# Encoder layer step with two gated feed-forwards, mixed attention and modulation

A Trainium2 kernel in Tile, and a series of changes to it. Each change is traced through the code, then its result is given.

The kernel runs a gated feed-forward (`h1`), a mixing stage with two kinds of attention, and a second gated feed-forward (`h3`) over three token blocks. Matrices are cut into high and low float32r halves and multiplied with three products; the fast rounds use a Strassen-type scheme in `strassen`. Side work such as the modulation columns in `mod_all`, the operand sums in `combos` and the residual and normalisation in `between` sits in generators in `side`, and `step` advances the first one between products. Part of each feed-forward is traced under `manual_schedule`, where VectorE, ScalarE and TensorE issue in code order. PSUM is split into two `p2` slots, three `p1` slots and one `pc` slot, and much of the scratch in SBUF shares the five slots of tag `h`.

## The inputs

The reference program's inputs, by name, type and shape:

~~~text
x_prompt: float32 [1, 1024, 1024]
x_sample: float32 [1, 32, 1024]
cache_a_k: float32 [1, 1, 512, 8, 64]
cache_a_v: float32 [1, 1, 512, 8, 64]
cache_b_k: float32 [1, 1, 128, 2, 64]
cache_b_v: float32 [1, 1, 128, 2, 64]
c_prompt: float32 [1, 1024]
c_sample: float32 [1, 1024]
w_mod: float32 [1, 1024, 9216]
b_mod: float32 [1, 9216]
norm_gains: float32 [1, 6, 1024]
w1_gate: float32 [1, 1024, 2816]
w1_up: float32 [1, 1024, 2816]
w1_down: float32 [1, 2816, 1024]
w_in: float32 [1, 1024, 2304]
w_out: float32 [1, 1024, 1024]
group_gains: float32 [1, 1024]
rel_bias_a: float32 [1, 8, 257]
t5_bias_table: float32 [8, 32]
sinks_b: float32 [1, 8]
w2_gate: float32 [1, 1024, 2816]
w2_up: float32 [1, 1024, 2816]
w2_down: float32 [1, 2816, 1024]
~~~

## The kernel

This version passes the check below. Parts that the changes do not touch are left out, as marked.

~~~python
from contextlib import ExitStack
import concourse.bass as bass
import concourse.tile as tile
from concourse import mybir
from concourse._compat import with_exitstack
F32 = mybir.dt.float32
F32R = mybir.dt.float32r
I32 = mybir.dt.int32
AF = mybir.ActivationFunctionType
OP = mybir.AluOpType
AX = mybir.AxisListType
PSUM = bass.MemoryType.PSUM
DRAM = bass.MemoryType.DRAM
D = 1024
KT = D // 128
DFF = 2816
NF = DFF // 128
SEQ = 1024
DEC = 32
PAST = 512
WIN_B = 128
EPS = 1e-6
NEG = -1e30
TB = [(0, 384), (384, 384), (768, 288)]
SEGS = [[(0, 384, 0)], [(0, 384, 0)], [(0, 256, 0), (256, 288, 1)]]
# ... lines 26 to 30 left out
PACE = 2
FAST = 10
OUTSTEP = 6
ABREAST = 1
POOL_ADDS = (1, 2)
GN1 = 55
SC = (1, 3)
SCB = 1
JN = (1, 3)
JR = (1, 3)
JG = (1,)
JF = (3,)
FF = True
SQE = "ggvv"
EV = 5
GNP = (0,)
PB = (1, 1, 1)
XFIRST = True
XAT = 99
INORDER = True
START = "x02nw1y3"
LEAD = 2
LAST = 3
PLAIN = 6
FFN1 = {"ux": 3, "r": 4, "w": 4, "g": 6, "s": 11}
FFN2 = {"ux": 3, "g": 6, "s": 11, "r": 4, "w": 4}
MIX = {"w": 8, "r": 3, "g": 5, "s": 5, "m": 1}
MODS = [(("ux", 6), ("r", 2))] * 4
PRIME = 0
PFILL = 5
KEARLY = 1
KB = 0
SPLIT = "vav"
LEAD_B = 2
MANUAL = False
WAIT = 3
PREP = 3
STAGES = ((0, 34), (37, 54))
RATE = 1.0
INLINE = {mybir.EngineType.DVE, mybir.EngineType.Activation, mybir.EngineType.PE}
OUTS = (0,) * 13 + (1,) * 5
LAG = 0.5
KEEP = [(5, 6, 7), None, None]
@with_exitstack
def encoder_step(ctx: ExitStack, tc, x_prompt, x_sample, cache_a_k, cache_a_v, cache_b_k, cache_b_v,
# ... lines 76 to 80 left out
    consts = ctx.enter_context(tc.tile_pool(name="consts", bufs=1))
    upool = ctx.enter_context(tc.tile_pool(name="upool", bufs=1))
    hpool = ctx.enter_context(tc.tile_pool(name="hpool", bufs=5))
    small = ctx.enter_context(tc.tile_pool(name="small", bufs=4))
    ps2 = ctx.enter_context(tc.tile_pool(name="ps2", bufs=2, space=PSUM))
    ps1 = ctx.enter_context(tc.tile_pool(name="ps1", bufs=3, space=PSUM))
    psc = ctx.enter_context(tc.tile_pool(name="psc", bufs=1, space=PSUM))
    dram = ctx.enter_context(tc.tile_pool(name="dram", bufs=1, space=DRAM))
    phase, pools = ctx.enter_context(ExitStack()), {}
    def open_pools(name, **sizes):
        phase.close()
        pools.clear()
        for tag, bufs in sizes.items():
            pools[tag] = phase.enter_context(tc.tile_pool(name=name + tag, bufs=bufs, reuse_waits="tile"))
    def t_tile(tag, shape, name, dt=F32):
        return pools[tag].tile(shape, dt, name=name, tag=tag)
    def u_tile(tb, name, dt):
        if tb < 2:
            return upool.tile([128, KT, 384], dt, name=name, tag="u", bufs=6)
        return upool.tile([128, KT, 288], dt, name=name, tag="v", bufs=3)
    def g_tile(shape, name, dt=F32):
        return t_tile("g", shape, name, dt)
    def h_tile(shape, name, dt=F32):
        return hpool.tile(shape, dt, name=name, tag="h")
    def s_tile(shape, name, dt=F32):
        return t_tile("s", shape, name, dt)
    def p2(name, shape=(128, 2, 512)):
        return ps2.tile(list(shape), F32, name=name, tag="p2")
    def pc(name, shape=(128, 512)):
        return psc.tile(list(shape), F32, name=name, tag="pc")
    def p1(name, shape=(128, 512)):
        return ps1.tile(list(shape), F32, name=name, tag="p1")
# ... lines 113 to 116 left out
    def load_x(tb):
        t0, w = TB[tb]
        n = w // 128
        if tb < 2:
            X = upool.tile([128, 3, D], F32, name="X", tag="u", bufs=6)
        else:
            X = upool.tile([128, 2, D], F32, name="X2", tag="v", bufs=3)
# ... lines 124 to 129 left out
    XIN = {}
    if XFIRST:
        XIN[0] = load_x(0)
    jp = consts.tile([128, 128], I32, name="jp")
    ge.iota(jp, pattern=[[1, 128]], base=0, channel_multiplier=-1)
    ident = consts.tile([128, 128], F32, name="ident")
    ve.tensor_scalar(ident, jp, 0.0, None, op0=OP.is_equal)
    ones = consts.tile([128, 1], F32, name="ones")
# ... lines 138 to 148 left out
    cst = consts.tile([128, 128], F32, name="cst")
    ve.tensor_copy(cst, cp[:, :128])
    csil = consts.tile([128, KT, 32], F32, name="csil")
# ... lines 152 to 154 left out
    modT = consts.tile([128, 2, 72], F32, name="modT")
    acoef = consts.tile([128, 3, 2, KT], F32, name="acoef")
    gcoef = consts.tile([128, 3, 2, KT], F32, name="gcoef")
    def gain(i):
        return cst[:, 72 + 8 * i:80 + 8 * i]
    def mod_chunk(n):
# ... lines 161 to 180 left out
        cs = slice(4 * n, 4 * n + 4)
        ve.tensor_reduce(modT[:, :, cs], pt.rearrange("p b (g j) -> p j b g", g=4)[:, 0:2],
                         axis=AX.X, op=OP.add)
        coefs(4 * n, 4 * n + 4)
    def coefs(first, last):
        for seg in range(first // 8, (last + 7) // 8):
            lo, hi = max(first, 8 * seg), min(last, 8 * seg + 8)
            cs, ks, n = slice(lo, hi), slice(lo - 8 * seg, hi - 8 * seg), hi - lo
            ve.tensor_tensor(modT[:, :, cs], modT[:, :, cs],
                             cst[:, None, cs].to_broadcast([128, 2, n]), op=OP.add)
            sub, kind = divmod(seg, 3)
            if kind == 1:
                ve.scalar_tensor_tensor(acoef[:, sub, :, ks], modT[:, :, cs], 1.0,
                                        gain(2 * sub)[:, None, ks].to_broadcast([128, 2, n]),
                                        op0=OP.add, op1=OP.mult)
            elif kind == 2:
                ve.scalar_tensor_tensor(gcoef[:, sub, :, ks], modT[:, :, cs], 1.0 if sub == 1 else 0.5,
                                        gain(2 * sub + 1)[:, None, ks].to_broadcast([128, 2, n]),
                                        op0=OP.mult, op1=OP.mult)
    def mod_all(first, last):
        pieces = [(c0, g) for c0 in range(first, last, 3) for g in range(4)]
        tiles = {}
        def fetch(i):
            if i < len(pieces):
                c0, g = pieces[i]
                w = 128 * min(3, last - c0)
                r = tiles[i] = h_tile([128, 2, 384], "wma")[:, :, :w]
                dma.dma_start(r, w_mod[0, 256 * g:256 * (g + 1), 128 * c0:128 * c0 + w]
                              .rearrange("(k p) n -> p k n", p=128))
        fetch(0)
        for i, (c0, g) in enumerate(pieces):
            n = min(3, last - c0)
            if g == 0:
                acc = [s_tile([128, 384], "macc")[:, :128 * n] for _ in range(2)]
            fetch(i + 1)
            r = tiles.pop(i)
            for kk in range(2):
                k = 2 * g + kk
                for j in range(2):
                    c = csil[:, k, j:j + 1]
                    if k == 0:
                        ae.activation(acc[j], r[:, kk], AF.Copy, scale=c)
                    else:
                        ve.scalar_tensor_tensor(acc[j], r[:, kk], c, acc[j], op0=OP.mult, op1=OP.add)
                yield
            if g == 3:
                yield
                yield
                pt = pc("pmt", (128, 4, 128))[:, :n]
                for j in range(2):
                    if j:
                        pt = pc("pmt", (128, 4, 128))[:, :n]
                    for b in range(n):
                        te.transpose(pt[:, b, :], acc[j][:, 128 * b:128 * b + 128], ident)
                    yield
                    ve.tensor_reduce(modT[:, j, c0:c0 + n], pt, axis=AX.X, op=OP.add)
                coefs(c0, c0 + n)
                yield
    def mod_and_bias():
        bias = bias_rows()
        for _ in range(3):
            next(bias)
            yield
        for n, _ in enumerate(mod_all(16, 64)):
            if n % 4 == 3:
                next(bias, None)
            yield
        for _ in bias:
            yield
    ub = {}
    def bias_rows():
        ta = s_tile([8, 257], "ta")
        dma.dma_start(ta, rel_bias_a[0])
        ua = s_tile([8, 384], "ua")
        ve.memset(ua[:, 0:128], 0.0)
        ve.tensor_scalar(ua[:, 128:384], ta[:, 0:256], ta[:, 0:1], None, op0=OP.subtract)
        tt = s_tile([8, 32], "tt")
        dma.dma_start(tt, t5_bias_table)
        yield
        ubt = s_tile([8, 384], "ubt")
        for lo, hi, b in T5_RANGES:
            ve.tensor_copy(ubt[:, lo + 255:hi + 256], tt[:, b:b + 1].to_broadcast([8, hi - lo + 1]))
        ve.memset(ubt[:, 383:384], 0.0)
        rows = {}
        for kind, u in (("A", ua), ("B", ubt)):
            rows[kind] = dram.tile([8, 384], F32, name="rows_" + kind)
            dma.dma_start(rows[kind], u)
            ub[kind] = dram.tile([8, 128, 384], F32, name="skew_" + kind)
        yield
        for kind in "BA":
            for h in range(8):
                yield
                dma.dma_start(ub[kind][h], rows[kind][h:h + 1, :].to_broadcast([128, 384]))
                yield
        sk = consts.tile([128, 8], F32, name="sk")
        dma.dma_start(sk, bass.AP(tensor=sinks_b.tensor, offset=sinks_b.offset, ap=[[0, 128], [1, 8]]))
        sks = consts.tile([64, 4], F32, name="sks")
        for h in range(2):
            dma.dma_start(sks[32 * h:32 * h + 32], bass.AP(tensor=sinks_b.tensor, offset=sinks_b.offset + h,
                                                          ap=[[0, 32], [2, 4]]))
        nsk = consts.tile([128, 8], F32, name="nsk")
        ve.tensor_scalar(nsk, sk, -1.0, None, op0=OP.mult)
        ub["sk"], ub["sks"], ub["nsk"] = sk, sks, nsk
# ... lines 284 to 302 left out
    def split_cols(wm, c):
        return split_w(wm[0, :, 128 * c:128 * c + 128].rearrange("(k p) n -> p k n", p=128))
    def split_rows(wm, r):
        return split_w(wm[0, 128 * r:128 * r + 128, :].rearrange("p (k n) -> p k n", n=128))
    def split_vcols(wm, c0):
        out = []
        for h in range(2):
# ... lines 310 to 316 left out
    def mm3(ps, w, k, hi, lo, start, stop):
        te.matmul(ps, w[:, 0, k], hi, start=start, stop=False)
        te.matmul(ps, w[:, 0, k], lo, start=False, stop=False)
        te.matmul(ps, w[:, 1, k], hi, start=False, stop=stop)
    def rsqrt(v, n, m):
        y = small.tile([128, 4], F32, name="ry")
        t = small.tile([128, 4], F32, name="rt")
# ... lines 324 to 330 left out
    def token_cols(w):
        return [(c, min(128, w - c)) for c in range(0, w, 128)]
    def sumsq(src, kts, w, bank, ends, fold=True):
        n = len(kts) // 2
        pss = bank("pss")
# ... lines 336 to 363 left out
    def rstd_cols(pss, w, scale):
        cols = token_cols(w)
        v = small.tile([128, 4], F32, name="rv")
# ... lines 367 to 375 left out
    waits = [0]
    def mean_rstd(src, kts, w, scale, ends, bank=None):
        bank = bank or pc
        pss = yield from sumsq(src, kts, w, bank, ends)
        y = rstd_cols(pss, w, scale)
        for _ in range(waits[0]):
            yield
        pr = bank("pr")
        for j, (c0, m) in enumerate(token_cols(w)):
            te.matmul(pr[:, c0:c0 + m], y[:m, j:j + 1].to_broadcast([m, 128]), ident[:m, :m], start=True, stop=True)
        yield
        return pr
    def norm_h(x, tb, j, H, ahead=0):
        w = TB[tb][1]
        r = yield from mean_rstd(x, range(KT), w, 1.0 / D, JN)
        if tb < 2:
            halves = [pools["ux"].tile([128, 2, 4, 384], F32R, name="h", tag="ux") if (j, tb, q) == (0, 0, 0) else
                      upool.tile([128, 2, 4, 384], F32R, name="h", tag="u", bufs=6) for q in range(2)]
            hi, lo = [[halves[k // 4][:, e, k % 4, :] for k in range(KT)] for e in range(2)]
            H[tb] = hi, lo, halves
        else:
            vs = [u_tile(tb, name, F32R) for name in ("h_hi", "h_lo")]
            hi, lo = [[v[:, k, :] for k in range(KT)] for v in vs]
            H[tb] = hi, lo, None
        def scaled(c, gated):
            n = h_tile([128, 2, 384], "n")
            if gated:
                for q in range(2):
                    k = 2 * c + q
                    for a, b, st in SEGS[tb]:
                        ve.scalar_tensor_tensor(n[:, q, a:b], x[:, k, a:b], acoef[:, j, st, k:k + 1], r[:, a:b],
                                                op0=OP.mult, op1=OP.mult)
            else:
                ve.tensor_tensor(n[:, :, :w], x[:, 2 * c:2 * c + 2, :w],
                                 r[:, None, :w].to_broadcast([128, 2, w]), op=OP.mult)
            return n
        ns = [scaled(c, False) for c in range(ahead)]
        if ns:
            yield "ahead"
        for c in range(KT // 2):
            n = ns[c] if ns else scaled(c, True)
            yield
            for q in range(2):
                k = 2 * c + q
                for a, b, st in SEGS[tb]:
                    sh = modT[:, st, 24 * j + k:24 * j + k + 1]
                    z = n[:, q, a:b]
                    if ns:
                        ac = acoef[:, j, st, k:k + 1]
                        ae.activation(hi[k][:, a:b], z, AF.Identity, bias=sh, scale=ac)
                        ve.tensor_scalar(z, z, ac, sh, op0=OP.mult, op1=OP.add)
                        (ge if q else ve).tensor_tensor(lo[k][:, a:b], z, hi[k][:, a:b], op=OP.subtract)
                    else:
                        ae.activation(hi[k][:, a:b], z, AF.Identity, bias=sh)
                        if k % 4 < 3 or j == 2:
                            ve.scalar_tensor_tensor(lo[k][:, a:b], z, sh, hi[k][:, a:b], op0=OP.add, op1=OP.subtract)
                        else:
                            ae.activation(z, z, AF.Identity, bias=sh)
                            ge.tensor_tensor(lo[k][:, a:b], z, hi[k][:, a:b], op=OP.subtract)
            yield
    xs_dram = [[dram.tile([128, KT, TB[tb][1]], F32, name=f"xs{i}{tb}") for tb in range(3)] for i in range(3)]
    def resid(f, tb, j):
        w = TB[tb][1]
        r = yield from mean_rstd(f, range(KT), w, 1.0 / D, JR)
        for c in range(KT // 2):
            s = slice(2 * c, 2 * c + 2)
            x = h_tile([128, 2, 384], "xr")
            dma.dma_start(x[:, :, :w], xs_dram[j][tb][:, s, :])
            for k in (2 * c, 2 * c + 1):
                for a, b, st in SEGS[tb]:
                    ve.scalar_tensor_tensor(f[:, k, a:b], f[:, k, a:b], gcoef[:, j, st, k:k + 1], r[:, a:b],
                                            op0=OP.mult, op1=OP.mult)
            yield
            (ge if c in POOL_ADDS else ve).tensor_tensor(f[:, s, :], f[:, s, :], x[:, :, :w], op=OP.add)
            yield
    def token_tiles(tb):
        t0, w = TB[tb]
        return [(t0 + c, c, 128) for c in range(0, w - w % 128, 128)] + ([(SEQ, w - DEC, DEC)] if w % 128 else [])
    side, turn = [], [0]
    def step(n):
        for _ in range(n):
            while side:
                turn[0] += 1
                i = turn[0] % min(ABREAST, len(side))
                try:
                    next(side[i])
                    break
                except StopIteration:
                    side.pop(i)
    def finish():
        while side:
            step(1)
    done = set()
    def begin(key, gen, first=False):
        side.insert(0 if first else len(side), marked(key, gen))
    def marked(key, gen):
        yield from gen
        done.add(key)
    def need(key):
        while key not in done:
            step(1)
    def between(f, tb, j, H):
        yield from resid(f, tb, j)
        dma.dma_start(xs_dram[j + 1][tb], f)
        yield from norm_h(f, tb, j + 1, H)
    deferred = []
    def flush():
        while deferred:
            deferred.pop(0)()
    def pair_of(src, at=None):
        w = at if at is not None else t_tile("w", [128, 2, 4, 128], "w", F32R)
        ae.activation(w[:, 0], src, AF.Copy)
        deferred.append(lambda: ve.tensor_tensor(w[:, 1], src, w[:, 0], op=OP.subtract))
        return w[:, 0], w[:, 1]
    class Mat:
        def __init__(self, wm, gi):
            self.r = []
            for d in range(2):
                r = t_tile("r", [128, 4, 256], "raw")
                dma.dma_start(r, wm[0, 512 * d:512 * d + 512, 256 * gi:256 * gi + 256]
                              .rearrange("(k p) n -> p k n", p=128))
                self.r.append(r)
            self.a = {f"A{f + 1}{d + 1}": self.r[d][:, :, 128 * f:128 * f + 128] for f in range(2) for d in range(2)}
            self.done, self.places = {}, []
        def of(self, name):
            a = self.a
            if name not in a:
                x, y, op = {"S1": ("A21", "A22", OP.add), "S2": ("S1", "A11", OP.subtract),
                            "S3": ("A11", "A21", OP.subtract), "S4": ("A12", "S2", OP.subtract)}[name]
                x, y = self.of(x), self.of(y)
                a[name] = h_tile([128, 4, 128], "ws")
                ve.tensor_tensor(a[name], x, y, op=op)
            return a[name]
        def begin(self, name):
            if name not in self.done:
                self.done[name] = pair_of(self.of(name), self.places.pop(0) if self.places else None)
        def split(self, name):
            self.begin(name)
            flush()
            return self.done[name]
    class Rows:
        def __init__(self, wm, gi, whole):
            self.raw, self.w, self.whole = [], {}, {}
            for ff in (2 * gi, 2 * gi + 1):
# ... lines 520 to 524 left out
        def begin(self, q, hf):
            if (q, hf) not in self.w:
                at = self.whole[q][:, hf] if self.whole else None
                self.w[q, hf] = pair_of(self.raw[q][:, 4 * hf:4 * hf + 4], at)
    def product(ps, w, x, first, last):
        n = len(x[0])
        for k in range(n):
            for q, (a, b) in enumerate(((0, 0), (0, 1), (1, 0))):
                te.matmul(ps, w[a][:, k, :], x[b][k], start=first and k == 0 and q == 0,
                          stop=last and k == n - 1 and q == 2, skip_group_check=True)
    def combos(H, out, tags, parts):
        def u(tag, name):
            if tag == "ux":
                return pools["ux"].tile([128, 2, 4, 384], F32R, name=name, tag="ux")
            return upool.tile([128, 2, 4, 384], F32R, name=name, tag="u", bufs=6)
        t = out.setdefault("tiles", {})
        tags = dict(tags)
        def cut(name, s, v):
            o = t[name]
            ae.activation(o[:, 0, s, :], v, AF.Copy)
            deferred.append(lambda: ve.tensor_tensor(o[:, 1, s, :], v, o[:, 0, s, :], op=OP.subtract))
        def whole(x, s):
            z = h_tile([128, 2, 384], "z")
            ve.tensor_tensor(z, x[:, 0, s, :].bitcast(F32), x[:, 1, s, :].bitcast(F32), op=OP.add)
            return z
        def give(name):
            out[name] = [[t[name][:, e, k, :] for k in range(4)] for e in range(2)]
        steps = (slice(0, 2), slice(2, 4))
        if 0 in parts:
            for name in ("T3", "T1", "T2"):
                t[name] = u(tags[name], name.lower())
            for s in steps:
                z11 = whole(H[1][2][1], s)
                z10 = whole(H[1][2][0], s)
                z00 = whole(H[0][2][0], s)
                yield
                ve.tensor_tensor(z11, z11, z10, op=OP.subtract)
                yield
                cut("T3", s, z11)
                ve.tensor_tensor(z10, z10, z00, op=OP.subtract)
                yield
                cut("T1", s, z10)
                ve.tensor_tensor(z00, z00, z11, op=OP.add)
                yield
                cut("T2", s, z00)
                yield
            for name in ("T3", "T1", "T2"):
                give(name)
        if 1 in parts:
            t["T4"] = u(tags["T4"], "t4")
            for s in steps:
                z01 = whole(H[0][2][1], s)
                z2 = whole(t["T2"], s)
                yield
                ve.tensor_tensor(z01, z01, z2, op=OP.subtract)
                cut("T4", s, z01)
                yield
            give("T4")
    def rounds(key):
        both, n = (0, 1, 2), NF // 2
        if key == "h3":
            return [(g, (tb,)) for tb in both for g in range(LEAD)] + [(g, both) for g in range(LEAD, n)]
        return [(g, (0, 1)) for g in range(LAST)] + [(g, both) for g in range(LAST, n)] + \
            [(g, (2,)) for g in range(LAST)]
    def paces(key, r, what, blocks, n):
        if key == "h3" and len(blocks) == 1:
            return 6
        if r == 0 or len(blocks) == 1:
            return 5
        if key == "h1" and r < PLAIN:
            return (3 if len(blocks) == 2 else 2) if what == "g" else 1
        return int(what == "g" and (n not in (1, 4) or (key, r) == ("h1", PLAIN)))
    STRASSEN = [("A11", "B11", "a", 2), ("A12", "B21", "a", 2), ("S2", "T2", "b", 0), ("S1", "T1", "d", 0),
                ("S3", "T3", "b", 0), ("A22", "T4", "e", 2), ("A21", None, None, 2), ("S4", "B22", "d", 0)]
    def ffn(key, H, tags, F, facc, wg, wu, wd, key_out, after, behind):
        plan = rounds(key)
        begun = set()
        final = {tb: max(i for i, (g, t) in enumerate(plan) if tb in t) for tb in range(3)}
        T, sl, gs, loaded = {}, {}, {}, {}
        fast = {r for r, (g, t) in enumerate(plan) if len(t) == 3 and (key == "h3" or g >= PLAIN)}
        fixed = (min(fast), len(plan) - 1) if key == "h3" else (LAST, NF // 2)
        stages = []
        for r, (gi, blocks) in enumerate(plan):
            held = [stages.pop()] if r else []
            stages += [(r, "g"), *held, (r, "u"), (r, "d")]
        def load(i):
            if i >= len(stages) or stages[i] in loaded:
                return
            r, what = stages[i]
            gi, blocks = plan[r]
            if what == "d":
                loaded[r, what] = Rows(wd, gi, key == "h1" and len(blocks) == 1)
            else:
                loaded[r, what] = Mat((wg, wu)[what == "u"], gi)
        def ready(i, piece):
            if i >= len(stages):
                return
            load(i)
            m = loaded[stages[i]]
            if stages[i][1] == "d":
                m.begin(piece, 0)
            else:
                m.begin(("A11", "A12")[piece])
        def made(r, what, f, tb, src):
            w = TB[tb][1]
            if what == "g":
                if (r, f, tb) not in sl:
                    sl[r, f, tb] = s_tile([128, 384], "sl")[:, :w]
                ae.activation(sl[r, f, tb], src, AF.Silu)
                return
            v = sl[r, f, tb]
            g = gs[r, f, tb] = g_tile([128, 2, 384], "gg", F32R)
            ve.tensor_tensor(v, v, src, op=OP.mult)
            ae.activation(g[:, 0, :w], v, AF.Copy)
            deferred.append(lambda: ve.tensor_tensor(g[:, 1, :w], v, g[:, 0, :w], op=OP.subtract))
        def half(tb, d):
            return [e[4 * d:4 * d + 4] for e in H[tb][:2]]
        def plain(r, what, m, tbs, early):
# ... lines 643 to 646 left out
            for n, (f, tb) in enumerate(todo):
# ... lines 648 to 653 left out
                for d in range(2):
                    product(ps[:, :w], m.done[f"A{f + 1}{d + 1}"], half(tb, d), d == 0, d == 1)
                    if len(tbs) == 1 and f == 0:
                        m.begin(f"A2{d + 1}")
                    elif len(tbs) == 1:
                        early(d)
                if len(tbs) > 1:
                    k = n - f * len(tbs)
                    if k < 2:
                        early(k) if f else m.begin(f"A2{k + 1}")
                if last:
                    made(r, what, *last)
                flush()
                last = f, tb, ps[:, :w]
                step(paces(key, r, what, tbs, n))
            made(r, what, *last)
        def strassen(r, what, m, early):
            w, w2 = 384, TB[2][1]
            B = {"B11": half(0, 0), "B21": half(0, 1), "B22": half(1, 1)}
            banks, v = {}, {}
            def bank(name):
                if name not in banks:
                    if name in "01":
                        t = p2("g2")
                        banks["0"], banks["1"] = t[:, 0, :w2], t[:, 1, :w2]
                    else:
                        banks[name] = (pc if name == "e" else p1)("g" + name)[:, :w]
                return banks[name]
            def temp(name, f, tb):
                v[name] = s_tile([128, 384], "sl" if what == "g" else "ut")
                if what == "g":
                    sl[r, f, tb] = v[name]
                return v[name]
            def plus(out, b, x):
                ve.tensor_tensor(out, banks[b], v[x], op=OP.add)
            def after_product(name):
                if name == "A12":
                    made(r, what, 0, 0, banks["a"])
                elif name == "S2":
                    plus(temp("u", 0, 1), "b", "s")
                elif name == "S3":
                    plus(v["s"], "b", "s")
                    plus(temp("c", 1, 1), "d", "s")
                    made(r, what, 1, 1, v["c"])
                elif name == "A22":
                    plus(v["s"], "e", "s")
                    made(r, what, 1, 0, v["s"])
                elif name == "A21":
                    made(r, what, 0, 2, banks["0"])
                    made(r, what, 1, 2, banks["1"])
                elif name == "S4":
                    plus(v["u"], "d", "u")
                    made(r, what, 0, 1, v["u"])
            names = [x[0] for x in STRASSEN]
            for n, (name, x, at, blk2) in enumerate(STRASSEN):
# ... lines 709 to 712 left out
                if x:
                    product(bank(at), w_, B.get(x) or T[x], name in ("A11", "S2", "S1", "A22"), True)
                if blk2:
                    f, d = int(name[1]) - 1, int(name[2]) - 1
                    product(bank(str(f)), w_, half(2, d), name in ("A11", "A22"), True)
                if n == 0:
                    ae.activation(temp("s", 1, 0), banks["a"], AF.Copy)
# ... lines 720 to 723 left out
                if n:
                    after_product(names[n - 1])
                flush()
                if n < 5:
                    m.of(names[n + 3])
                step(paces(key, r, what, (0, 1, 2), n))
            after_product(names[-1])
        owns = {}
        def down(r, tb, m, mp):
            w = TB[tb][1]
            if mp == 0:
                owns[tb] = tb not in begun
                begun.add(tb)
                if owns[tb]:
                    F[tb] = facc(tb)
                if r == final[tb]:
                    if key_out != "y" or tb == 1:
                        finish()
                    owns[tb, "own"] = marked((key_out, tb), after(tb))
            ps = p2("dn")
            for s in range(2):
                k = 2 * mp + s
                for q in range(2):
                    g, (h, l) = gs[r, q, tb], m.w[q, k // 4]
                    te.matmul(ps[:, s, :w], h[:, k % 4, :], g[:, 0, :w], start=q == 0, stop=False)
                    te.matmul(ps[:, s, :w], h[:, k % 4, :], g[:, 1, :w], start=False, stop=False)
                    te.matmul(ps[:, s, :w], l[:, k % 4, :], g[:, 0, :w], start=False, stop=q == 1)
            o = F[tb][:, 2 * mp:2 * mp + 2, :]
            if owns[tb]:
                ae.activation(o, ps[:, :, :w], AF.Copy)
            else:
                ve.tensor_tensor(o, ps[:, :, :w], o, op=OP.add)
            if r == final[tb]:
                next(owns[tb, "own"])
            step(1 if key == "h3" or r not in fast or mp % 2 == 0 or tb == 2 else 0)
            if r == final[tb] and mp == KT // 2 - 1:
                side.append(owns[tb, "own"])
        load(0)
        yield
        load(1)
        yield
        if key == "h3":
            begin((key, 2), between(F2[2], 2, 1, H3))
        steady = ExitStack()
        for i, (r, what) in enumerate(stages):
            gi, blocks = plan[r]
            if key == "h1" and (r, what) == (0, "u"):
                continue
            if what != "d":
                for tb in blocks if r else ():
                    need((key, tb))
            if (r, what) == (min(fast), "g"):
                need((key, "T"))
                flush()
                if key == "h1":
                    begin((key, "T4"), combos(H, T, tags, (1,)), first=True)
            if (r, what) == (fixed[0], "g"):
                steady.enter_context(tc.manual_schedule(engines=INLINE))
            if (r, what) == (fixed[1], "u" if key == "h3" else "g"):
                flush()
                steady.close()
            load(i)
            m = loaded[r, what]
            if what == "d":
                load(i + 1)
                ending = any(r == final[tb] for tb in blocks)
                todo = [(tb, mp) for tb in blocks for mp in range(4)] if ending else \
                    [(tb, mp) for h in range(2) for tb in blocks for mp in (2 * h, 2 * h + 1)]
                for q in range(2):
                    m.begin(q, 0)
                for n, (tb, mp) in enumerate(todo):
                    flush()
                    if n < 2:
                        m.begin(n, 1)
                    if n >= len(todo) - 2:
                        ready(i + 1, n - len(todo) + 2)
                    down(r, tb, m, mp)
            elif key == "h1" and r == 0:
                mu = loaded[r, "u"]
                mu.places = wide() + [t_tile("r", [128, 2, 4, 128], "w", F32R)]
                for tb in blocks:
                    need((key, tb))
                    last = tb == blocks[-1]
                    plain(r, "g", m, [tb], lambda k: None)
                    plain(r, "u", mu, [tb], lambda k, last=last: last and ready(i + 2, k))
            elif r in fast:
                load(i + 1)
                for name in ("A11", "A12"):
                    m.begin(name)
                strassen(r, what, m, lambda k: ready(i + 1, k))
            else:
                load(i + 1)
                flush()
                if what == "g" and r == (PLAIN - 1 if key == "h1" else 2 * LEAD):
                    begin((key, "T"), combos(H, T, tags, (0,) if key == "h1" else (0, 1)), first=key == "h1")
                plain(r, what, m, blocks, lambda k: ready(i + 1, k))
            if what == "u" or key == "h1" and (r, what) == (0, "g"):
                behind(r, gi)
        flush()
    def wide():
        t = upool.tile([128, 3, 2, 4, 128], F32R, name="wu", tag="u", bufs=6)
        return [t[:, i] for i in range(3)]
    XT, H1 = [None] * 3, [None] * 3
    def transpose_x(tb, X, xs):
        xt = XT[tb] = u_tile(tb, "xt", F32)
        for i, (t, c0, n) in enumerate(token_tiles(tb)):
# ... lines 830 to 833 left out
            for hf in range(2):
                (ae.copy if hf else ve.tensor_copy)(xt[:, 4 * hf:4 * hf + 4, c0:c0 + n], pt[:, 4 * hf:4 * hf + 4, :n])
            yield
    def start(tb):
        if tb not in XIN:
            XIN[tb] = load_x(tb)
        yield from transpose_x(tb, *XIN[tb])
        yield from norm_h(XT[tb], tb, 0, H1, 0 if tb else 4)
        if tb == 2:
            for t in range(3):
                dma.dma_start(xs_dram[0][t], XT[t])
    F1 = [None] * 3
    H2, H3 = [None] * 3, [None] * 3
    def mod_rest(r, gi):
        if r == 0:
            in_order.close()
            begin("mod", mod_and_bias())
    ffn1 = ffn("h1", H1, (("T3", "ux"), ("T1", "u"), ("T2", "ux"), ("T4", "u")), F1, lambda tb: u_tile(tb, "facc", F32),
               w1_gate, w1_up, w1_down, "h2", lambda tb: between(F1[tb], tb, 0, H2), mod_rest)
    first = start(0)
    for o in START:
        if o == "x":
            next(first)
        elif o == "n":
            for said in first:
                if said == "ahead":
                    break
        elif o == "w":
            next(ffn1)
        elif o == "y":
            XIN[1] = load_x(1)
        else:
            mod_chunk(int(o))
    next(ffn1)
    for tb in range(3):
        begin(("h1", tb), start(tb) if tb else first)
    for _ in ffn1:
        pass
    def v_proj(ws, vt, vs):
        def piece(t, c0, n):
            tb = next(b for b in range(3) if t < sum(TB[b]) or b == 2)
            ps = p1("pv")
# ... lines 876 to 902 left out
    def run(gen):
        for _ in gen:
            pass
# ... lines 906 to 928 left out
    class TileA:
        def __init__(self, p, i):
            self.p, self.i = p, i
            self.k0 = max(0, i - 4)
            self.L = (i + 1 - self.k0) * 128
            self.P, self.PT = [None, None], [None, None]
        def pre(self):
            T = self.T = s_tile([128, 2, 128], "qz")
# ... lines 937 to 941 left out
        def qk(self, h):
            p, i, k0, L = self.p, self.i, self.k0, self.L
            KQ = kqa[p][0]
            bias = prep[("A", p)]["bias"]
            bw = min(L, 256)
            S = p2("S", (128, 1024))
# ... lines 948 to 954 left out
            nm = small.tile([128, 1], F32, name="nm")
            ve.tensor_reduce(nm, S[:, :L], axis=AX.X, op=OP.max, negate=True)
            den = small.tile([128, 1], F32, name="den")
            P = g_tile([128, 640], "P")
# ... lines 959 to 965 left out
        def tr(self, h):
            P, nt = self.P[h], self.L // 128
            PT = h_tile([128, 5, 128], "PT")
# ... lines 969 to 982 left out
    class TileB:
        def __init__(self, p, i):
            self.p, self.i = p, i
            self.k0 = max(0, i - 1)
            self.nt = i + 1 - self.k0
        def pre(self):
            q = qb[self.p][0][:, 128 * self.i:128 * self.i + 128]
            T = self.T = h_tile([128, 4, 128], "qs", F32R)
# ... lines 991 to 993 left out
        def qk(self, hh):
# ... lines 995 to 998 left out
            T = self.T
            bias = prep[("B", p)]["bias"]
            S = p2("Sb")
# ... lines 1002 to 1006 left out
            nm = small.tile([128, 2], F32, name="nmb")
            ve.tensor_reduce(nm, S[:, :, :L], axis=AX.X, op=OP.max, negate=True)
            ve.tensor_tensor(nm, nm, ub["nsk"][:, 2 * p:2 * p + 2], op=OP.min)
            es = small.tile([128, 2], F32, name="es")
            ve.tensor_tensor(es, nm, ub["sk"][:, 2 * p:2 * p + 2], op=OP.add)
            den = small.tile([128, 2], F32, name="denb")
            P = g_tile([128, 2, 256], "Pb")
# ... lines 1014 to 1024 left out
        def tr(self, hh):
# ... lines 1026 to 1032 left out
            PT = h_tile([128, 2, 2, 128], "PTb")
# ... lines 1034 to 1042 left out
    class TileS:
        def __init__(self, kind, p):
            self.kind, self.p = kind, p
            self.Lc = PAST if kind == "A" else WIN_B
        def qk(self, hh):
# ... lines 1048 to 1050 left out
            L = Lc + DEC
# ... lines 1052 to 1056 left out
            S = p2("Ss", (64, 1024))
# ... lines 1058 to 1063 left out
            nm = small.tile([64, 1], F32, name="nm")
            den = small.tile([64, 1], F32, name="den")
            ve.tensor_reduce(nm, S[:, :L], axis=AX.X, op=OP.max, negate=True)
            if sk is not None:
                es = small.tile([64, 1], F32, name="es")
# ... lines 1069 to 1071 left out
            P = g_tile([64, 544], "Ps")
# ... lines 1073 to 1078 left out
        def tr(self, hh):
# ... lines 1080 to 1087 left out
            PT = h_tile([128, 5, 64], "PTs")
# ... lines 1089 to 1095 left out
                def vsl(j, h, kn):
                    return (cv[:, j, 64 * h:64 * h + 64] if j < 4 else vs[:, vo + 64 * h:vo + 64 * h + 64])
            else:
                c = p // 2
                def vsl(j, h, kn):
                    return (cbv if j == 0 else kvbs[:, 128:256])[:kn, 64 * c:64 * c + 64]
# ... lines 1102 to 1105 left out
    def load_qb(p):
        return split_cols(w_in, 12 + p)
    def start_qb(p, w):
# ... lines 1109 to 1111 left out
        qs = pools["m"].tile([128, DEC], F32, name="qbs", bufs=2)
        qb[p] = (qt, qs)
        return qk_proj(w, qt, qs, 0.125)
    def flow_qb(p, w):
        piece = start_qb(p, w)
        for tb in range(3):
            yield from piece(tb)
    va = {}
    def load_va(g):
        return split_vcols(w_in, 1024 + 256 * g)
    def start_va(g, ws):
        vt = t_tile("w", [128, 8, 256], "vt", F32)
        vs = pools["m"].tile([32, 256], F32, name="vs", bufs=3)
        va[g] = (vt, vs)
        return v_proj(ws, vt, vs)
    def rows_va(g):
        vt, vs = va[g]
        cols = slice(256 * g, 256 * g + 256)
        dma.dma_start(nav_p[0, 0].rearrange("(k p) h d -> p k (h d)", p=128)[:, :, cols], vt[:, 4:8, :])
        dma.dma_start(nav_s[0, 0].rearrange("t h d -> t (h d)")[:, cols], vs)
# ... lines 1132 to 1138 left out
    def load_ka(p):
        return split_cols(w_in, 4 + p)
    def load_qa(p):
        return split_cols(w_in, p)
    def flow_ka(p, w):
        KQ = t_tile("w", [128, 2, 1024], "KQ", F32)
        KQs = pools["m"].tile([128, 2, DEC], F32, name="KQs", bufs=3)
# ... lines 1146 to 1149 left out
    def flow_qa(p, w):
        KQ, KQs = kqa[p]
        piece = qk_proj(w, KQ[:, 1, :], KQs[:, 1, :], 0.125)
        for tb in range(3):
            yield from piece(tb)
# ... lines 1155 to 1196 left out
    kvbs = pools["m"].tile([32, 256], F32, name="vs", bufs=3)
    kv_piece, q0_piece, v0_piece = v_proj(wkv, kvb, kvbs), start_qb(0, wq0), start_va(0, wv0)
    KBANK = p1 if KB else pc
    KBc = pools["m"].tile([128, 2, 128], F32, name="KBc", bufs=1)
    KB2s = pools["m"].tile([128, 2, DEC], F32, name="KB2s", bufs=1)
    cbv = pools["m"].tile([128, 128], F32, name="cbv", bufs=1)
# ... lines 1203 to 1227 left out
    def rows_b():
        dma.dma_start(nbk_p[0, 0].rearrange("t h d -> t (h d)"), kvb[:, 7, 0:128])
        dma.dma_start(nbv_p[0, 0].rearrange("t h d -> t (h d)"), kvb[:, 7, 128:256])
        dma.dma_start(nbk_s[0, 0].rearrange("t h d -> t (h d)"), kvbs[:, 0:128])
        dma.dma_start(nbv_s[0, 0].rearrange("t h d -> t (h d)"), kvbs[:, 128:256])
    for tb in range(3):
# ... lines 1234 to 1238 left out
        if tb == 2:
            KSB = t_tile("w", [128, 2, 1024], "KSB", F32R)
# ... lines 1241 to 1254 left out
    O = [u_tile(tb, "o", F32) for tb in range(3)]
# ... lines 1256 to 1273 left out
    def unit_qb(p):
        return [(("B", p), lambda: load_qb(p), lambda w: flow_qb(p, w))]
    def unit_va(g):
        return [(("V", g), lambda: load_va(g), lambda w: flow_va(g, w))]
    def unit_qka(p):
        return [(("K", p), lambda: load_ka(p), lambda w: flow_ka(p, w)),
                (("A", p), lambda: load_qa(p), lambda w: flow_qa(p, w))]
    flows = [(*STAGES[0], unit_qb(1) + unit_qb(2) + unit_qb(3) + unit_va(1) + unit_qka(0)),
             (*STAGES[1], unit_qka(1) + unit_qka(2) + unit_qka(3))]
    COST = {"B": 10.6, "V": 23.4, "K": 10.6, "A": 10.6}
    OH = [None] * 3
# ... lines 1285 to 1305 left out
    def load_wo(m):
        wo[m] = split_cols(w_out, m)
# ... lines 1308 to 1325 left out
    N = len(tiles)
# ... lines 1327 to 1349 left out
    def lead(t):
        return LEAD_B if t < 36 else 1
# ... lines 1352 to 1356 left out
    todo.sort()
    def scores(n, half):
        while todo and todo[0][:2] <= (n, half):
            _, _, t, h = todo.pop(0)
# ... lines 1361 to 1408 left out
    XP = {}
    def tokens_first(tb):
        xp = upool.tile([128, 3, KT, 128], F32, name="xp", tag="u", bufs=6)
# ... lines 1412 to 1452 left out
    def facc2(tb):
        return u_tile(tb, "facc", F32) if tb else pools["ux"].tile([128, KT, 384], F32, name="facc", tag="ux")
# ... lines 1455 to 1458 left out
_INS = ["x_prompt", "x_sample", "cache_a_k", "cache_a_v", "cache_b_k", "cache_b_v", "c_prompt", "c_sample",
        "w_mod", "b_mod", "norm_gains", "w1_gate", "w1_up", "w1_down", "w_in", "w_out", "group_gains",
        "rel_bias_a", "t5_bias_table", "sinks_b", "w2_gate", "w2_up", "w2_down"]
_OUTS = [(1, 1024, 1024), (1, 32, 1024), (1, 1, 512, 8, 64), (1, 1, 512, 8, 64), (1, 1, 128, 2, 64),
         (1, 1, 128, 2, 64), (1, 1, 32, 8, 64), (1, 1, 32, 8, 64), (1, 1, 32, 2, 64), (1, 1, 32, 2, 64)]
def kernel(**inputs):
# ... lines 1465 to 1470 left out
    for name in _INS:
        a = _np.ascontiguousarray(inputs[name])
        arrays[f"in_{name}_dram"] = a
        args.append(nc.dram_tensor(f"in_{name}_dram", a.shape, mybir.dt.from_np(a.dtype), kind="ExternalInput").ap())
    for i, shape in enumerate(_OUTS):
        args.append(nc.dram_tensor(f"out_{i}_dram", shape, F32, kind="ExternalOutput").ap())
# ... lines 1477 to 1481 left out
~~~

## The check

Each version is built for the chip and then run in the instruction-level simulator with its race detector on. The run must end, and the outputs must be finite and agree with the reference within bounds. A version can fail by a data race (a PSUM bank conflict among them), a semaphore race, a deadlock, NaN or inf, wrong values, a read of memory that it has not written, or a refusal by the build. The simulator fills memory that was never written with NaN and refuses most reads of bytes that still belong to an earlier tile. Tile gives a tile its slot at its first write; tiles of one tag take their slots in the order in which the code first writes them, while other ready work may be reordered; a deadlock over slots is found when the kernel is built.

## Change 1, to the kernel above

~~~diff
--- before.py
+++ after.py
@@ -593,7 +593,7 @@
             return 5
         if key == "h1" and r < PLAIN:
             return (3 if len(blocks) == 2 else 2) if what == "g" else 1
-        return int(what == "g" and (n not in (1, 4) or (key, r) == ("h1", PLAIN)))
+        return int(what == "g" and n not in (1, 4) or r == PLAIN)
     STRASSEN = [("A11", "B11", "a", 2), ("A12", "B21", "a", 2), ("S2", "T2", "b", 0), ("S1", "T1", "d", 0),
                 ("S3", "T3", "b", 0), ("A22", "T4", "e", 2), ("A21", None, None, 2), ("S4", "B22", "d", 0)]
     def ffn(key, H, tags, F, facc, wg, wu, wd, key_out, after, behind):
~~~

The change makes `paces` return 1 after every product of round `PLAIN`, gate and up alike, for either `key`. Two things are to be checked: whether `mod_all`'s `pmt` tiles and `strassen`'s bank `e` follow each other through the one `pc` slot without a cyclic wait under `manual_schedule`, and whether the `wma` and `ws` tiles then live together fit the five `h` slots.

`psc` has `bufs=1`, so bank `e` and every `pmt` take the one `pc` slot in code order. `mod_all` writes a `pmt` in one call and reads it with `tensor_reduce` in the next, and `paces` gives one call per product. A `pmt` written after `A22` (n = 5) waits for `plus(v["s"], "e", "s")`, traced at n = 6 before that product's `step`, so no VectorE read of this `pmt` stands ahead of it. A `pmt` written after n = 4 makes `A22` wait for its reduction, called at n = 5 behind `after_product("S3")`, which reads banks `b` and `d` only. Neither wait closes a circle.

In `h1` the gate of round 6 already had one call per product, so the added calls fall in its up stage and in round 6 of `h3`. The `z` tiles are finished by then: `T4` takes five calls, after n = 0 to 4 of the gate, and `need((key, "T"))` precedes the `h3` round. `mod_all` holds pieces i and i + 1, two `wma`. At most three `ws` overlap, since `S4` is made at n = 4, after `S1`'s product. Three and two fill five slots.

Verdict: it passes the check.

Result: the version passed the check.

## Change 2, to the kernel above

This one passes the check and is taken as given; a later change starts from it.

~~~diff
--- before.py
+++ after.py
@@ -197,6 +197,7 @@
                 ve.scalar_tensor_tensor(gcoef[:, sub, :, ks], modT[:, :, cs], 1.0 if sub == 1 else 0.5,
                                         gain(2 * sub + 1)[:, None, ks].to_broadcast([128, 2, n]),
                                         op0=OP.mult, op1=OP.mult)
+    scant = [False]
     def mod_all(first, last):
         pieces = [(c0, g) for c0 in range(first, last, 3) for g in range(4)]
         tiles = {}
@@ -212,7 +213,12 @@
             n = min(3, last - c0)
             if g == 0:
                 acc = [s_tile([128, 384], "macc")[:, :128 * n] for _ in range(2)]
-            fetch(i + 1)
+            if i not in tiles:
+                fetch(i)
+                yield
+                yield
+            if not scant[0]:
+                fetch(i + 1)
             r = tiles.pop(i)
             for kk in range(2):
                 k = 2 * g + kk
@@ -226,16 +232,14 @@
             if g == 3:
                 yield
                 yield
-                pt = pc("pmt", (128, 4, 128))[:, :n]
                 for j in range(2):
-                    if j:
-                        pt = pc("pmt", (128, 4, 128))[:, :n]
+                    pt = pc("pmt", (128, 4, 128))[:, :n]
                     for b in range(n):
                         te.transpose(pt[:, b, :], acc[j][:, 128 * b:128 * b + 128], ident)
+                    ve.tensor_reduce(modT[:, j, c0:c0 + n], pt, axis=AX.X, op=OP.add)
+                    if j:
+                        coefs(c0, c0 + n)
                     yield
-                    ve.tensor_reduce(modT[:, j, c0:c0 + n], pt, axis=AX.X, op=OP.add)
-                coefs(c0, c0 + n)
-                yield
     def mod_and_bias():
         bias = bias_rows()
         for _ in range(3):
@@ -385,9 +389,9 @@
             te.matmul(pr[:, c0:c0 + m], y[:m, j:j + 1].to_broadcast([m, 128]), ident[:m, :m], start=True, stop=True)
         yield
         return pr
-    def norm_h(x, tb, j, H, ahead=0):
+    def norm_h(x, tb, j, H, ahead=0, bank=None):
         w = TB[tb][1]
-        r = yield from mean_rstd(x, range(KT), w, 1.0 / D, JN)
+        r = yield from mean_rstd(x, range(KT), w, 1.0 / D, JN, bank)
         if tb < 2:
             halves = [pools["ux"].tile([128, 2, 4, 384], F32R, name="h", tag="ux") if (j, tb, q) == (0, 0, 0) else
                       upool.tile([128, 2, 4, 384], F32R, name="h", tag="u", bufs=6) for q in range(2)]
@@ -434,9 +438,9 @@
                             ge.tensor_tensor(lo[k][:, a:b], z, hi[k][:, a:b], op=OP.subtract)
             yield
     xs_dram = [[dram.tile([128, KT, TB[tb][1]], F32, name=f"xs{i}{tb}") for tb in range(3)] for i in range(3)]
-    def resid(f, tb, j):
+    def resid(f, tb, j, bank=None):
         w = TB[tb][1]
-        r = yield from mean_rstd(f, range(KT), w, 1.0 / D, JR)
+        r = yield from mean_rstd(f, range(KT), w, 1.0 / D, JR, bank)
         for c in range(KT // 2):
             s = slice(2 * c, 2 * c + 2)
             x = h_tile([128, 2, 384], "xr")
@@ -474,10 +478,10 @@
     def need(key):
         while key not in done:
             step(1)
-    def between(f, tb, j, H):
-        yield from resid(f, tb, j)
+    def between(f, tb, j, H, bank=None):
+        yield from resid(f, tb, j, bank)
         dma.dma_start(xs_dram[j + 1][tb], f)
-        yield from norm_h(f, tb, j + 1, H)
+        yield from norm_h(f, tb, j + 1, H, 0, bank)
     deferred = []
     def flush():
         while deferred:
@@ -587,10 +591,8 @@
         return [(g, (0, 1)) for g in range(LAST)] + [(g, both) for g in range(LAST, n)] + \
             [(g, (2,)) for g in range(LAST)]
     def paces(key, r, what, blocks, n):
-        if key == "h3" and len(blocks) == 1:
-            return 6
         if r == 0 or len(blocks) == 1:
-            return 5
+            return 6 if key == "h3" else 5
         if key == "h1" and r < PLAIN:
             return (3 if len(blocks) == 2 else 2) if what == "g" else 1
         return int(what == "g" and (n not in (1, 4) or (key, r) == ("h1", PLAIN)))
@@ -728,8 +730,8 @@
                     m.of(names[n + 3])
                 step(paces(key, r, what, (0, 1, 2), n))
             after_product(names[-1])
-        owns = {}
-        def down(r, tb, m, mp):
+        owns, ends = {}, []
+        def down(r, tb, m, mp, n):
             w = TB[tb][1]
             if mp == 0:
                 owns[tb] = tb not in begun
@@ -737,7 +739,7 @@
                 if owns[tb]:
                     F[tb] = facc(tb)
                 if r == final[tb]:
-                    if key_out != "y" or tb == 1:
+                    if tb == (1 if key == "h3" else 2):
                         finish()
                     owns[tb, "own"] = marked((key_out, tb), after(tb))
             ps = p2("dn")
@@ -755,9 +757,13 @@
                 ve.tensor_tensor(o, ps[:, :, :w], o, op=OP.add)
             if r == final[tb]:
                 next(owns[tb, "own"])
-            step(1 if key == "h3" or r not in fast or mp % 2 == 0 or tb == 2 else 0)
+            if key == "h3" and r == final[tb] or len(plan[r][1]) == 1 or r == 0:
+                step(1)
+            elif r != final[tb]:
+                step(int(n in ((3, 6, 7, 8, 9) if len(plan[r][1]) == 3 else (2, 3, 5, 6))))
             if r == final[tb] and mp == KT // 2 - 1:
-                side.append(owns[tb, "own"])
+                side.insert(sum(x in ends for x in side) if key == "h1" else len(side), owns[tb, "own"])
+                ends.append(owns[tb, "own"])
         load(0)
         yield
         load(1)
@@ -777,6 +783,8 @@
                 flush()
                 if key == "h1":
                     begin((key, "T4"), combos(H, T, tags, (1,)), first=True)
+            if key == "h1" and (r, what) in ((PLAIN - 1, "g"), (PLAIN, "u")):
+                scant[0] = what == "g"
             if (r, what) == (fixed[0], "g"):
                 steady.enter_context(tc.manual_schedule(engines=INLINE))
             if (r, what) == (fixed[1], "u" if key == "h3" else "g"):
@@ -797,7 +805,7 @@
                         m.begin(n, 1)
                     if n >= len(todo) - 2:
                         ready(i + 1, n - len(todo) + 2)
-                    down(r, tb, m, mp)
+                    down(r, tb, m, mp, n)
             elif key == "h1" and r == 0:
                 mu = loaded[r, "u"]
                 mu.places = wide() + [t_tile("r", [128, 2, 4, 128], "w", F32R)]
@@ -849,7 +857,7 @@
             in_order.close()
             begin("mod", mod_and_bias())
     ffn1 = ffn("h1", H1, (("T3", "ux"), ("T1", "u"), ("T2", "ux"), ("T4", "u")), F1, lambda tb: u_tile(tb, "facc", F32),
-               w1_gate, w1_up, w1_down, "h2", lambda tb: between(F1[tb], tb, 0, H2), mod_rest)
+               w1_gate, w1_up, w1_down, "h2", lambda tb: between(F1[tb], tb, 0, H2, p1 if tb == 1 else pc), mod_rest)
     first = start(0)
     for o in START:
         if o == "x":
~~~

## Change 3, on top of change 2

~~~diff
--- before.py
+++ after.py
@@ -197,7 +197,7 @@
                 ve.scalar_tensor_tensor(gcoef[:, sub, :, ks], modT[:, :, cs], 1.0 if sub == 1 else 0.5,
                                         gain(2 * sub + 1)[:, None, ks].to_broadcast([128, 2, n]),
                                         op0=OP.mult, op1=OP.mult)
-    scant = [False]
+    depth = [2]
     def mod_all(first, last):
         pieces = [(c0, g) for c0 in range(first, last, 3) for g in range(4)]
         tiles = {}
@@ -217,8 +217,9 @@
                 fetch(i)
                 yield
                 yield
-            if not scant[0]:
-                fetch(i + 1)
+            for j in range(i + 1, i + 1 + depth[0]):
+                if j not in tiles:
+                    fetch(j)
             r = tiles.pop(i)
             for kk in range(2):
                 k = 2 * g + kk
@@ -558,6 +559,7 @@
             for name in ("T3", "T1", "T2"):
                 t[name] = u(tags[name], name.lower())
             for s in steps:
+                flush()
                 z11 = whole(H[1][2][1], s)
                 z10 = whole(H[1][2][0], s)
                 z00 = whole(H[0][2][0], s)
@@ -577,10 +579,11 @@
         if 1 in parts:
             t["T4"] = u(tags["T4"], "t4")
             for s in steps:
+                flush()
                 z01 = whole(H[0][2][1], s)
-                z2 = whole(t["T2"], s)
-                yield
-                ve.tensor_tensor(z01, z01, z2, op=OP.subtract)
+                for e in range(2):
+                    ve.tensor_tensor(z01, z01, t["T2"][:, e, s, :].bitcast(F32), op=OP.subtract)
+                yield
                 cut("T4", s, z01)
                 yield
             give("T4")
@@ -594,7 +597,7 @@
         if r == 0 or len(blocks) == 1:
             return 6 if key == "h3" else 5
         if key == "h1" and r < PLAIN:
-            return (3 if len(blocks) == 2 else 2) if what == "g" else 1
+            return 3 if what == "g" else 2
         return int(what == "g" and (n not in (1, 4) or (key, r) == ("h1", PLAIN)))
     STRASSEN = [("A11", "B11", "a", 2), ("A12", "B21", "a", 2), ("S2", "T2", "b", 0), ("S1", "T1", "d", 0),
                 ("S3", "T3", "b", 0), ("A22", "T4", "e", 2), ("A21", None, None, 2), ("S4", "B22", "d", 0)]
@@ -739,7 +742,7 @@
                 if owns[tb]:
                     F[tb] = facc(tb)
                 if r == final[tb]:
-                    if tb == (1 if key == "h3" else 2):
+                    if key_out != "y" or tb == 1:
                         finish()
                     owns[tb, "own"] = marked((key_out, tb), after(tb))
             ps = p2("dn")
@@ -783,8 +786,8 @@
                 flush()
                 if key == "h1":
                     begin((key, "T4"), combos(H, T, tags, (1,)), first=True)
-            if key == "h1" and (r, what) in ((PLAIN - 1, "g"), (PLAIN, "u")):
-                scant[0] = what == "g"
+            if key == "h1" and (r, what) in ((PLAIN - 2, "u"), (PLAIN - 1, "g"), (PLAIN, "u")):
+                depth[0] = int(r == PLAIN)
             if (r, what) == (fixed[0], "g"):
                 steady.enter_context(tc.manual_schedule(engines=INLINE))
             if (r, what) == (fixed[1], "u" if key == "h3" else "g"):
~~~

The change prefetches `wma` by a variable `depth`, flushes inside `combos`, subtracts both `T2` halves directly, quickens `h1`'s plain rounds, and restores `finish` for each `h1` block. Two things are to be checked: whether held `wma` tiles and `combos`' `z` tiles fit the five `h` slots under in-order issue, and whether both halves of `T2` are written before `T4`'s subtractions read them.

`depth[0]` is 2 until stage (4, "u"), so `mod_all` holds at most pieces i, i + 1 and i + 2. It is 0 from there until stage (6, "u"), and the six products of (4, "u") make two calls each. Three pieces are used up in nine calls or fewer: one, two and two for the `kk` halves, and four behind `g == 3`. Twelve are made, so one `wma` at most is held when `combos` starts. Its second pass opens with `flush()`, which issues the low-half subtractions of `z10` and `z00` before the new `whole` writes on VectorE. Three `z` and one `wma` take four of five slots. The `T4` part holds one `z`, one `wma` and at most three `ws`: five.

`T2`'s high half is written in `cut`, its low half by a deferred subtraction. In `h1`, `need((key, "T"))` ends the first `combos` and `flush()` runs what is deferred before `T4` is begun. In `h3` one generator does both parts, and the `flush()` heading the `T4` loop follows the last `cut("T2", s, z00)`. Both writes precede both subtractions in code, so the tracked dependencies order them.

Verdict: it passes the check.

Result: the version passed the check.

## Change 4, on top of change 3

~~~diff
--- before.py
+++ after.py
@@ -597,7 +597,7 @@
         if r == 0 or len(blocks) == 1:
             return 6 if key == "h3" else 5
         if key == "h1" and r < PLAIN:
-            return 3 if what == "g" else 2
+            return (3 if len(blocks) == 2 else 2) if what == "g" else 1
         return int(what == "g" and (n not in (1, 4) or (key, r) == ("h1", PLAIN)))
     STRASSEN = [("A11", "B11", "a", 2), ("A12", "B21", "a", 2), ("S2", "T2", "b", 0), ("S1", "T1", "d", 0),
                 ("S3", "T3", "b", 0), ("A22", "T4", "e", 2), ("A21", None, None, 2), ("S4", "B22", "d", 0)]
@@ -742,7 +742,7 @@
                 if owns[tb]:
                     F[tb] = facc(tb)
                 if r == final[tb]:
-                    if key_out != "y" or tb == 1:
+                    if tb == (1 if key == "h3" else 2):
                         finish()
                     owns[tb, "own"] = marked((key_out, tb), after(tb))
             ps = p2("dn")
~~~

The change restores the slower `paces` for `h1` rounds below `PLAIN` and calls `finish` in `h1` only at the last round of `tb` 2. Two things are to be checked: whether `mod_all` has written the `gcoef`, `acoef` and `modT` columns that `between` reads for `tb` 0 and 1, and whether `wma` tiles still held when `combos` starts leave it enough `h` slots.

`between` for `tb` 0 and 1 reads `gcoef` from columns 16 to 23, `modT` 24 to 31 and `acoef` from 32 to 39. `mod_all` starts at 16 in groups of three, so column 39 ends the eighth group: 3 + 8·12 = 99 calls. A piece that was not fetched ahead adds two calls; the stages with `depth[0]` at 0 give `mod` 28 calls, room for seven such pieces, and one more may follow, 16 calls in all. From round 3 to the final products of `tb` 0 the steps left to `mod` are 121. That covers 115. The later columns are completed by the `finish` of `tb` 2. `tb` 1 takes its `pss` and `pr` from `p1`, so they do not occupy `pc`.

`depth[0]` drops to 0 at (4, "u"), whose six products make one call each. The worst start is a `g == 3` piece after its first half: one call, four calls, then one half of the next piece, leaving two `wma`. Three `z` make five, and `flush()` retires the first pass's `z` before the second. By round 6 one `wma`, one `z` and three `ws` remain.

Verdict: it passes the check.

Result: the version passed the check.

## Change 5, to the kernel above

~~~diff
--- before.py
+++ after.py
@@ -737,7 +737,7 @@
                 if owns[tb]:
                     F[tb] = facc(tb)
                 if r == final[tb]:
-                    if key_out != "y" or tb == 1:
+                    if tb == (1 if key == "h3" else 2):
                         finish()
                     owns[tb, "own"] = marked((key_out, tb), after(tb))
             ps = p2("dn")
~~~

The change makes `down` call `finish` in `h1` only at the final round of `tb` 2, no longer at those of `tb` 0 and 1. Two things are to be checked: whether overlapping `between` generators and `mod_all` can share the single `pc` slot for `pss`, `pr` and `pmt` without a cyclic wait, and whether `mod_all` writes `gcoef`, `acoef` and `modT` before `between` reads them.

`psc` has one slot, and `pss`, `pr` and `pmt` all use it. `mod_and_bias` needs 3 + 16·13 = 211 calls; up to the final products of `tb` 0 and 1 (round 10) the paced steps total 220, of which `combos` takes 14. It is therefore unfinished and stays at `side[0]`, the only entry stepped. `down` calls `next(owns[tb, "own"])` four times for `tb` 0, appends that generator behind it, then does the same for `tb` 1.

In code order `pc` goes to `tb` 0's `pss`, a `pmt`, `tb` 1's `pss`, another `pmt` behind it, then `tb` 0's `pr` and the `pss` of its `norm_h`. `tb` 1's `pss` is released by its `rstd_cols`, which takes `v` from `small`. `side` runs `tb` 0 first, so that `v` follows the `v` of `tb` 0's `norm_h`. The latter needs `norm_h`'s `pss`, which waits behind the `pmt`, and the `pmt` waits for `tb` 1's `pss`. The circle is closed over one slot.

The columns `between` reads, up to 39, take 3 + 8·13 = 107 calls; rounds 3 onward alone supply 158. That order holds, but `pmt` never gets its slot.

Verdict: it deadlocks.

Result: the version deadlocked.

~~~text
DeadlockException: Deadlock detected!
Tile pmt_7051 (needed by I-7052, InstMatmult from kernel.py::234) is waiting for a slot of tag 'pc' of pool 'psc' (bufs=1); all of that tag's slots are held by pss_7004.
Tile raw_9084 (needed by I-9085, InstDMACopy from kernel.py::298) is waiting for a slot of tag 'r' of pool 'mxr' (bufs=3); all of that tag's slots are held by bias_8739, raw_8834, raw_8839.
If the tiles on a line above must be live at the same time, raise bufs= for their tag or give some of them another tag.
  line 1477, in kernel: with _tile.TileContext(nc, schedule_with_timeline_sim=True) as tc:
~~~

## Change 6, on top of change 3

~~~diff
--- before.py
+++ after.py
@@ -559,7 +559,6 @@
             for name in ("T3", "T1", "T2"):
                 t[name] = u(tags[name], name.lower())
             for s in steps:
-                flush()
                 z11 = whole(H[1][2][1], s)
                 z10 = whole(H[1][2][0], s)
                 z00 = whole(H[0][2][0], s)
@@ -579,7 +578,6 @@
         if 1 in parts:
             t["T4"] = u(tags["T4"], "t4")
             for s in steps:
-                flush()
                 z01 = whole(H[0][2][1], s)
                 for e in range(2):
                     ve.tensor_tensor(z01, z01, t["T2"][:, e, s, :].bitcast(F32), op=OP.subtract)
@@ -742,7 +740,7 @@
                 if owns[tb]:
                     F[tb] = facc(tb)
                 if r == final[tb]:
-                    if key_out != "y" or tb == 1:
+                    if tb == (1 if key == "h3" else 2):
                         finish()
                     owns[tb, "own"] = marked((key_out, tb), after(tb))
             ps = p2("dn")
@@ -786,8 +784,8 @@
                 flush()
                 if key == "h1":
                     begin((key, "T4"), combos(H, T, tags, (1,)), first=True)
-            if key == "h1" and (r, what) in ((PLAIN - 2, "u"), (PLAIN - 1, "g"), (PLAIN, "u")):
-                depth[0] = int(r == PLAIN)
+            if key == "h1" and (r, what) in ((PLAIN - 1, "g"), (PLAIN, "u")):
+                depth[0] = int(what == "u")
             if (r, what) == (fixed[0], "g"):
                 steady.enter_context(tc.manual_schedule(engines=INLINE))
             if (r, what) == (fixed[1], "u" if key == "h3" else "g"):
~~~

The change removes the `flush` calls from `combos`, calls `finish` in `h1` only for `tb` 2, and sets `depth` to zero one stage later. Two things are to be checked: whether second-pass `z` tiles get `h` slots under in-order issue while `deferred` subtractions and `wma` tiles hold others, and whether `mod_all` has written the coefficients `between` reads for `tb` 0 and 1.

`depth[0]` is still 2 when stage (5, "g") begins, and the paced steps since `mod` was begun number 121 against the 195 calls `mod_and_bias` needs. Whichever piece i it stopped in, pieces i + 1 and i + 2 are fetched and unread, so at least two `wma` hold `h` slots. `combos` is put first in `side`, so their readers are traced only after it.

`plain` calls `flush()` once per product and then `step(3)`. Product n = 0 makes the three `z` and cuts `T3`. After n = 1 come three calls with no `flush` between: cut `T1` from `z10`, cut `T2` from `z00`, and the second pass's `whole` calls. `z10` and `z00` still await deferred subtractions. Two `wma`, `z10`, `z00` and the new `z11` fill five slots, and the new `z10` has none. Under `manual_schedule` VectorE issues in code order; the subtractions that would free `z10` and `z00`, and the last reads of each `wma`, all stand behind that blocked write. Nothing can release a slot.

The coefficients are not at fault: columns up to 39 are traced well before round 10's final products, and the stop in round 5 comes first.

Verdict: it deadlocks.

Result: the version deadlocked.

~~~text
DeadlockException: Deadlock detected!
Tile raw_3532 (needed by I-3533, InstDMACopy from kernel.py::500) is waiting for a slot of tag 'r' of pool 'f1r' (bufs=4); all of that tag's slots are held by raw_3097, raw_3099, raw_3334, raw_3336.
Tile z_3178 (needed by I-3179, InstTensorTensor from kernel.py::553) is waiting for a slot of tag 'h' of pool 'hpool' (bufs=5); all of that tag's slots are held by wma_3020, wma_3058, z_3135, z_3137, z_3176.
Tile pmt_3254 (needed by I-3255, InstMatmult from kernel.py::239) is waiting for a slot of tag 'pc' of pool 'psc' (bufs=1); all of that tag's slots are held by pmt_3249.
If the tiles on a line above must be live at the same time, raise bufs= for their tag or give some of them another tag.
  line 1486, in kernel: with _tile.TileContext(nc, schedule_with_timeline_sim=True) as tc:
~~~
